# Split-precision stick-breaking scores in spare weight-tile columns, with re-timed gate loads, key scaling, convolution taps and output norm around the delta rule

A Trainium2 kernel in raw Bass, reviewed for correctness before it was run.

## The reference

~~~python
import jax, jax.numpy as jnp
from jax import lax
import numpy as np
D_MODEL = 1024
BATCH = 1
SEQ = 512
DEPTH = 1
SB_HEADS = 8
SB_HEAD_DIM = 64
SB_BLOCK = 128
DN_HEADS = 4
DN_KEY_DIM = 128
DN_VALUE_DIM = 128
DN_CONV = 4
DN_CHUNK = 64
D_FF = 2816
N_MOD = 9
EPS = 1e-6
SB_W = SB_HEADS * SB_HEAD_DIM
DN_QK_W = DN_HEADS * DN_KEY_DIM
DN_V_W = DN_HEADS * DN_VALUE_DIM
IN_SPLITS = (SB_W, SB_W, SB_W, DN_QK_W, DN_QK_W, DN_V_W, DN_V_W, DN_HEADS, DN_HEADS, D_MODEL, D_MODEL)
IN_WIDTH = 3 * SB_W + 2 * DN_QK_W + 2 * DN_V_W + 2 * DN_HEADS + 2 * D_MODEL
kernel_name = "hybrid_stickbreak_gdn_macaron_adaln"
def rms_norm(x, gain):
    xf = x.astype(jnp.float32)
    y = xf * lax.rsqrt(jnp.mean(xf * xf, axis=-1, keepdims=True) + EPS)
    return (y * gain.astype(jnp.float32)).astype(x.dtype)
def l2_norm(x):
    xf = x.astype(jnp.float32)
    return xf * lax.rsqrt(jnp.sum(xf * xf, axis=-1, keepdims=True) + EPS)
def modulate(x, shift, scale):
    return x * (1.0 + scale) + shift
def swiglu(u, w_in, w_out):
    a, b = jnp.split(u @ w_in, 2, axis=-1)
    return (jax.nn.silu(a) * b) @ w_out
def causal_depthwise_conv(x, w):
    k = w.shape[0]
    return lax.conv_general_dilated(
        x, w[:, None, :].astype(x.dtype), window_strides=(1,), padding=[(k - 1, 0)],
        dimension_numbers=("NWC", "WIO", "NWC"), feature_group_count=x.shape[-1])
def stick_breaking_attention(q, k, v):
    seq = q.shape[2]
    scale = SB_HEAD_DIM ** -0.5
    outs = []
    for blk in range(seq // SB_BLOCK):
        start = blk * SB_BLOCK
        end = start + SB_BLOCK
        qb = q[:, :, start:end]
        kb = k[:, :, :end]
        vb = v[:, :, :end]
        z = jnp.einsum("bhqd,bhkd->bhqk", qb, kb, preferred_element_type=jnp.float32) * scale
        t_pos = start + jnp.arange(SB_BLOCK)[:, None]
        s_pos = jnp.arange(end)[None, :]
        causal = s_pos < t_pos
        log_beta = jax.nn.log_sigmoid(z)
        log_keep = jnp.where(causal, jax.nn.log_sigmoid(-z), 0.0)
        later = lax.cumsum(log_keep, axis=3, reverse=True) - log_keep
        w = jnp.where(causal, jnp.exp(log_beta + later), 0.0)
        outs.append(jnp.einsum("bhqk,bhkd->bhqd", w.astype(v.dtype), vb))
    return jnp.concatenate(outs, axis=2)
def gated_delta_rule_chunked(q, k, v, g, beta):
    bsz, seq, nh, dk = q.shape
    dv = v.shape[-1]
    c = DN_CHUNK
    n = seq // c
    f32 = jnp.float32
    q = q.astype(f32) * (dk ** -0.5)
    chunk = lambda a: a.astype(f32).transpose(0, 2, 1, 3).reshape(bsz, nh, n, c, a.shape[-1])
    q, k, v = chunk(q), chunk(k), chunk(v)
    g = jnp.cumsum(g.astype(f32).transpose(0, 2, 1).reshape(bsz, nh, n, c), axis=-1)
    beta = beta.astype(f32).transpose(0, 2, 1).reshape(bsz, nh, n, c)
    kb = k * beta[..., None]
    vb = v * beta[..., None]
    incl = jnp.tril(jnp.ones((c, c), dtype=bool))
    strict = jnp.tril(jnp.ones((c, c), dtype=bool), -1)
    diff = g[..., :, None] - g[..., None, :]
    decay = jnp.where(incl, jnp.exp(jnp.where(incl, diff, 0.0)), 0.0)
    lower = jnp.where(strict, jnp.einsum("bhnid,bhnjd->bhnij", kb, k) * decay, 0.0)
    rhs = jnp.concatenate([vb, kb * jnp.exp(g)[..., None]], axis=-1)
    sol = lax.linalg.triangular_solve(lower, rhs, left_side=True, lower=True, unit_diagonal=True)
    u, w = sol[..., :dv], sol[..., dv:]
    a_qk = jnp.where(incl, jnp.einsum("bhnid,bhnjd->bhnij", q, k) * decay, 0.0)
    def step(state, inp):
        q_c, k_c, u_c, w_c, g_c, a_c = inp
        v_new = u_c - jnp.matmul(w_c, state)
        o = jnp.matmul(q_c * jnp.exp(g_c)[..., None], state) + jnp.matmul(a_c, v_new)
        g_last = g_c[..., -1]
        k_dec = k_c * jnp.exp(g_last[..., None] - g_c)[..., None]
        state = state * jnp.exp(g_last)[..., None, None] + jnp.einsum("bhcd,bhce->bhde", k_dec, v_new)
        return state, o
    xs = tuple(jnp.moveaxis(a, 2, 0) for a in (q, k, u, w, g, a_qk))
    state0 = jnp.zeros((bsz, nh, dk, dv), f32)
    _, o = lax.scan(step, state0, xs)
    o = jnp.moveaxis(o, 0, 2).reshape(bsz, nh, seq, dv)
    return o.transpose(0, 2, 1, 3)
def hybrid_mixer(u, w_in, g_q_sb, g_k_sb, w_conv, a_log, dt_bias, g_dn_out, w_up_sb, w_up_dn, w_out):
    bsz, seq, _ = u.shape
    offsets = [int(o) for o in np.cumsum(IN_SPLITS)[:-1]]
    (q_sb, k_sb, v_sb, q_dn, k_dn, v_dn, z_dn, b_dn, a_dn, r_sb, r_dn) = jnp.split(u @ w_in, offsets, axis=-1)
    to_heads = lambda t: t.reshape(bsz, seq, SB_HEADS, SB_HEAD_DIM)
    q_a = rms_norm(to_heads(q_sb), g_q_sb).transpose(0, 2, 1, 3)
    k_a = rms_norm(to_heads(k_sb), g_k_sb).transpose(0, 2, 1, 3)
    v_a = to_heads(v_sb).transpose(0, 2, 1, 3)
    y_sb = stick_breaking_attention(q_a, k_a, v_a)
    y_sb = y_sb.transpose(0, 2, 1, 3).reshape(bsz, seq, SB_W) @ w_up_sb
    qkv = jax.nn.silu(causal_depthwise_conv(jnp.concatenate([q_dn, k_dn, v_dn], axis=-1), w_conv))
    q_b, k_b, v_b = jnp.split(qkv, [DN_QK_W, 2 * DN_QK_W], axis=-1)
    q_b = l2_norm(q_b.reshape(bsz, seq, DN_HEADS, DN_KEY_DIM))
    k_b = l2_norm(k_b.reshape(bsz, seq, DN_HEADS, DN_KEY_DIM))
    v_b = v_b.reshape(bsz, seq, DN_HEADS, DN_VALUE_DIM)
    beta = jax.nn.sigmoid(b_dn.astype(jnp.float32))
    g = -jnp.exp(a_log.astype(jnp.float32)) * jax.nn.softplus(a_dn.astype(jnp.float32) + dt_bias.astype(jnp.float32))
    o = gated_delta_rule_chunked(q_b, k_b, v_b, g, beta)
    o = rms_norm(o, g_dn_out) * jax.nn.silu(z_dn.reshape(bsz, seq, DN_HEADS, DN_VALUE_DIM).astype(jnp.float32))
    y_dn = o.reshape(bsz, seq, DN_V_W).astype(u.dtype) @ w_up_dn
    merged = jax.nn.sigmoid(r_sb) * y_sb + jax.nn.sigmoid(r_dn) * y_dn
    return merged @ w_out
def setup_inputs(seed: int = 0) -> dict:
    key = jax.random.key(seed)
    ks = jax.random.split(key, 24)
    nrm = lambda k, shape, fan_in: jax.random.normal(k, shape, jnp.float32) * (fan_in ** -0.5)
    gain = lambda k, shape: 1.0 + 0.02 * jax.random.normal(k, shape, jnp.float32)
    dt = jnp.exp(jax.random.uniform(ks[14], (DEPTH, DN_HEADS), jnp.float32, np.log(1e-3), np.log(1e-1)))
    return {
        "x": jax.random.normal(ks[0], (BATCH, SEQ, D_MODEL), jnp.float32),
        "c": jax.random.normal(ks[1], (BATCH, D_MODEL), jnp.float32),
        "w_ada": nrm(ks[2], (DEPTH, D_MODEL, N_MOD * D_MODEL), D_MODEL),
        "b_ada": 0.02 * jax.random.normal(ks[3], (DEPTH, N_MOD * D_MODEL), jnp.float32),
        "g_ffn1": gain(ks[4], (DEPTH, D_MODEL)),
        "w_ffn1_in": nrm(ks[5], (DEPTH, D_MODEL, 2 * D_FF), D_MODEL),
        "w_ffn1_out": nrm(ks[6], (DEPTH, D_FF, D_MODEL), D_FF),
        "g_mix": gain(ks[7], (DEPTH, D_MODEL)),
        "w_in": nrm(ks[8], (DEPTH, D_MODEL, IN_WIDTH), D_MODEL),
        "g_q_sb": gain(ks[9], (DEPTH, SB_HEAD_DIM)),
        "g_k_sb": gain(ks[10], (DEPTH, SB_HEAD_DIM)),
        "w_conv": nrm(ks[11], (DEPTH, DN_CONV, 2 * DN_QK_W + DN_V_W), DN_CONV),
        "a_log": jnp.log(jax.random.uniform(ks[12], (DEPTH, DN_HEADS), jnp.float32, 1.0, 16.0)),
        "dt_bias": dt + jnp.log(-jnp.expm1(-dt)),
        "g_dn_out": gain(ks[13], (DEPTH, DN_VALUE_DIM)),
        "w_up_sb": nrm(ks[15], (DEPTH, SB_W, D_MODEL), SB_W),
        "w_up_dn": nrm(ks[16], (DEPTH, DN_V_W, D_MODEL), DN_V_W),
        "w_out": nrm(ks[17], (DEPTH, D_MODEL, D_MODEL), D_MODEL),
        "g_ffn2": gain(ks[18], (DEPTH, D_MODEL)),
        "w_ffn2_in": nrm(ks[19], (DEPTH, D_MODEL, 2 * D_FF), D_MODEL),
        "w_ffn2_out": nrm(ks[20], (DEPTH, D_FF, D_MODEL), D_FF),
    }
def reference(x, c, w_ada, b_ada, g_ffn1, w_ffn1_in, w_ffn1_out, g_mix, w_in, g_q_sb, g_k_sb, w_conv,
              a_log, dt_bias, g_dn_out, w_up_sb, w_up_dn, w_out, g_ffn2, w_ffn2_in, w_ffn2_out):
    h = x
    cond = jax.nn.silu(c)
    for l in range(DEPTH):
        mod = cond @ w_ada[l] + b_ada[l]
        sh1, sc1, gt1, sh2, sc2, gt2, sh3, sc3, gt3 = [m[:, None, :] for m in jnp.split(mod, N_MOD, axis=-1)]
        u = modulate(rms_norm(h, g_ffn1[l]), sh1, sc1)
        h = h + 0.5 * gt1 * swiglu(u, w_ffn1_in[l], w_ffn1_out[l])
        u = modulate(rms_norm(h, g_mix[l]), sh2, sc2)
        h = h + gt2 * hybrid_mixer(u, w_in[l], g_q_sb[l], g_k_sb[l], w_conv[l], a_log[l], dt_bias[l],
                                   g_dn_out[l], w_up_sb[l], w_up_dn[l], w_out[l])
        u = modulate(rms_norm(h, g_ffn2[l]), sh3, sc3)
        h = h + 0.5 * gt3 * swiglu(u, w_ffn2_in[l], w_ffn2_out[l])
    return h.astype(x.dtype)
_drawn_inputs = setup_inputs
def setup_inputs(seed=0):
    import zlib
    import numpy as np
    out = dict(_drawn_inputs(seed))
    spreads = {}
    factors = {'g_ffn1': 6.603,
     'g_mix': 5.443,
     'g_q_sb': 32.003,
     'g_k_sb': 32.314,
     'g_dn_out': 24.198,
     'g_ffn2': 21.437}
    for name, (base, spread) in spreads.items():
        noise = np.random.default_rng([zlib.crc32(name.encode()), seed]).standard_normal(out[name].shape)
        drawn = base * np.exp(spread * noise) if base else spread * noise
        out[name] = __import__('jax').numpy.asarray(drawn.astype(out[name].dtype))
    for name, factor in factors.items():
        out[name] = (out[name] * factor).astype(out[name].dtype)
    return out
~~~

## The kernel before

This version passed the check below.

Parts that the change does not touch are left out, as marked.

~~~python
from contextlib import ExitStack
import concourse.bass as bass
from concourse import mybir
P = 128
S = 512
D = 1024
KD = D // P
FF = 2816
KF = FF // P
HALF = KF // 2
SBH, SBD = 8, 64
DNH = 4
NB = S // P
TAPS = 4
EPS = 1e-6
MODS = 9
PIECE = 256
EARLY = 2 * D // PIECE
LATE = 2 * KD
RAW = 4
ROUNDS = (MODS * KD - LATE) // 4
ROUND_AT = (0, 1, 4, 5, 2, 3) + tuple(range(6, ROUNDS))
MOD_ROUNDS = (0, 4, 6, ROUNDS - 2, ROUNDS)
PIECES = {2: (0,), 3: (1, 2), 4: (3,), 17: (4, 5), 18: (6, 7, 8), 19: (9, 10, 11, 12), 20: (13, 14, 15, 16), 21: (17, 18, 19)}
OUT_PIECE = 20
LAST_PIECE = OUT_PIECE + 4 * (D // P - 1)
FIRST = 4
F1_IN = KD - FIRST
F1_OUT = F1_IN + 2 * KF
SB_IN = F1_OUT + 2 * KD
DN_IN = SB_IN + 12
MERGE = DN_IN + 17 + 2 * KD
W_OUT = MERGE + KD
F2_IN = W_OUT + KD
F2_OUT = F2_IN + 2 * KF
UNITS = F2_OUT + 2 * KD
COL_DN = 3 * 512
COL_BA = COL_DN + 4 * 512
COL_RSB = COL_BA + 8
COL_RDN = COL_RSB + D
MIXED = [("ba", 0)] + [m for h in range(4) for m in (("conv", 1 + h), ("conv", 9 + h))] \
    + [("conv", 5 + h) for h in range(4)] + [("z", h) for h in range(4)] + [("gate", g) for g in range(16)]
PAIR_0 = 2
HIDDEN = -1.0e30
Z_0 = MIXED.index(("z", 0))
FILL_0 = Z_0 + 1
QUAD = KD // 2
FULL_STEPS = KD, KD // 2
MIX_0, MIX_LAST = (5, 5), (17, KF - 1)
MIX_PS = ("p1", "p5", "p6", "p3", "p4")
FIRST_STEPS = ("a_rest", "s2", "s4", "s2_lo", "s4_lo")
MIX_STEPS = ("a_top+", "c11", "a_rest+", "s2+", "c12", "s4+", "s2_lo+", "s4_lo+", "c22", "c21")
LAST_STEPS = ("a_top+", "c11", "c12", "c22", "c21")
FIRST_COPIES = ("t1", "t3", "t2", "t4", "s2", "s4")
MIX_COPIES = ("a_top+", "x1", "z5", "s3", "x2", "s2+", "s4+", "x3")
LAST_COPIES = ("a_top+", "x1", "z5", "s3", "x2", "x3")
WEIGHT_SUMS = ("s3", "s1")
OUT_PS = ("p1", "p2", "p5", "p6", "p3", "p4")
OUT_STEPS = ("s3", "s1", "s2", "s4", "c11", "s2_lo", "s3_lo", "s4_lo", "c12", "c22", "c21", "gated0", "gated1")
OUT_COPIES = ("x1", "s2", "s3", "z5", "s4", "x2", "x3")
OUT_TOKENS = ("f12", "f11", "t0", "f22", "t2", "t1", "f21", "t3", "lo0", "lo2", "lo1", "lo3")
HB = P // 2
ROWS = KD // 4
QB = P // 4
JOIN = 5
CONVS = [d for kind, d in MIXED if kind == "conv"]
SHADOW = {"keep": 18, "weights": 3, "y": 3}
FILL = {"silu": 12, "l2": 8, "start": 8, "prep": 10, "inv0": 2, "norm": 4, "level": 4, "join": 1, "solve": 2, "solved": 5, "step": 1, "carry": 1,
        "last": 2}
LAST_MIX_STEP = MIX_LAST[0] // 2
# ... lines 71 to 85 left out
def filler(step):
    class Fill:
        chunks, unit = 0, FILL_0
        def __call__(self, point):
            self.chunks += FILL[point]
            while self.unit < len(MIXED) and self.chunks >= KD:
                step(self.unit)
                self.unit, self.chunks = self.unit + 1, self.chunks - KD
        def rest(self, leave=0):
            while self.unit < len(MIXED) - leave:
                step(self.unit)
# ... lines 97 to 147 left out
def build(nc, x, c, w_ada, b_ada, g_ffn1, w_ffn1_in, w_ffn1_out, g_mix, w_in, g_q_sb, g_k_sb, w_conv,
          a_log, dt_bias, g_dn_out, w_up_sb, w_up_dn, w_out, g_ffn2, w_ffn2_in, w_ffn2_out, out):
    f32, f32r = mybir.dt.float32, mybir.dt.float32r
    ALU, ACT = mybir.AluOpType, mybir.ActivationFunctionType
# ... lines 152 to 158 left out
    with ExitStack() as ctx:
        def sb(name, shape, dt=f32, stack=ctx):
            return stack.enter_context(nc.sbuf_tensor(name, shape, dt))[tuple(slice(None) for _ in shape)]
        def sem(name):
            return ctx.enter_context(nc.semaphore(name))
# ... lines 164 to 290 left out
        kept = nc.dram_tensor("kept_gates", (2 * KD, P, S), f32, kind="Internal").ap()
        v_new = ssq[:, :].rearrange("p (h e) -> p h e", h=DNH)
        out_nat_cols = out[0].rearrange("(b p) n -> p b n", p=P)
        region = [ctx.enter_context(nc.psum_tensor(f"region{r}", [P, 3 * S], f32)) for r in range(2)]
        tail = ctx.enter_context(nc.psum_tensor("tail", [P, 2 * S], f32))
        def bank(b):
            t, k = (region[b // 3], b % 3) if b < 6 else (tail, b - 6)
            return t[:, k * S:(k + 1) * S]
        raw_tiles = raw.rearrange("p s k n -> p (s k) n")
        wh_tiles, wl_tiles = (t.rearrange("p s k n -> p (s k) n") for t in (w_hi, w_lo))
        def late(s):
            return (SB_IN, F2_IN)[s - 1]
        acc_all = ada_acc.rearrange("p n e -> p (n e)")
        halves = slice(0, S // 2), slice(S // 2, S)
        t_hi = (t1_hi_0, t2_hi_0, t3_hi, tuple(t4_hi_0)), (t1_hi, t2_hi, t3_hi, (t4_front[0], t4_back_hi))
        t_lo = (t1_lo_0, t2_lo_0, t3_lo_0, tuple(t4_lo_0)), (t1_lo, t2_lo, t3_lo, (t4_front[1], t4_back_lo))
        full, t_sum = (full_0, full_1), (t_sum_0, t_sum_1)
        def pieces(t, n):
            if n < 3:
                return [t[:, :, :]]
            return [t[:, 0:QUAD // 2, :], t[:, QUAD // 2:QUAD, :]]
        def token_parts(ts, n):
            return ts[n] if n == 3 else [ts[n][:, :, :]]
# ... lines 314 to 435 left out
        SH, SC, GT = [0, 3, 6], [1, 4, 7], [2, 5, 8]
        OFF = [0, 512, 1024, 896]
        WID = [S - P * j for j in range(NB)]
# ... lines 439 to 441 left out
        def _(sp):
# ... lines 443 to 501 left out
            for n, g in enumerate((g_q_sb, g_k_sb)):
                for half in range(2):
                    sp.dma_start(vec2_rows[49 + n:50 + n, half * SBD:half * SBD + SBD], g).then_inc(rates_in, 16)
            for n, g in enumerate((a_log, dt_bias)):
                sp.dma_start(alog_dt[:, n, :], g[0].partition_broadcast(P)).then_inc(rates_in, 16)
# ... lines 507 to 542 left out
            for n in range(SB_IN, F2_IN):
# ... lines 544 to 548 left out
                if MERGE + 2 <= n < MERGE + KD:
                    sp.wait_ge(part_ready, 2 * (n - MERGE - 1))
                    stored(sp, n + 1 - MERGE + KD)
                    load_gates(n - MERGE)
                load_next(n, 0, 0)
                if n == W_OUT:
                    sp.wait_ge(unit_done, W_OUT)
                if n in (MERGE, MERGE + 1) or W_OUT <= n < W_OUT + 6:
                    q = LAST_PIECE + (n - MERGE if n < W_OUT else 2 + n - W_OUT)
                    load_piece(q, piece_slot(q), q % 4)
                if n == MERGE:
                    stored(sp, KD + 2)
                    sp.wait_ge(uw_ps, NB)
                    load_gates(0)
                    load_gates(1)
            sp.wait_ge(early_ps, EARLY + 2)
            for phase, steps in ((F2_IN, KF // 2), (F2_OUT, KD // 2)):
                for i in laps(sp, steps, 3 if phase == F2_IN else steps, 1 if phase == F2_IN else 0):
                    for u in range(4):
                        load_next(phase, i, u)
# ... lines 569 to 571 left out
        def _(pool):
# ... lines 573 to 588 left out
            for half, base, sign in ((mean_64[:, 0:SBD], SBD - 1, -1), (mean_64[:, SBD:P], -SBD, 1)):
                pool.affine_select(out=half, in_=half, compare_op=ALU.is_ge, fill=0.0, base=base,
                                   pattern=[[0, SBD]], channel_multiplier=sign).then_inc(masks, 1)
            triangle(incl[:, :], 0, -1, ALU.is_ge).then_inc(masks, 1)
            triangle(upto[:, :], 0, 1, ALU.is_ge).then_inc(masks, 1)
# ... lines 594 to 608 left out
            pool.wait_ge(u_lo_ready, 3 * KD)
            pool.memset(pad[:, :, 0:TAPS - 1], 0.0).then_inc(zeroed, 1)
            pool.wait_ge(y_ps, SBH // 2)
            pool.wait_ge(conv_step, 48)
            m, sums = sys_t[:, 1, 0, :], sys_t[:, 1, 1, 0:HB]
# ... lines 614 to 651 left out
        def _(act):
            def split_hi(phase, i, u):
# ... lines 654 to 662 left out
                if is_static(n) and n == KD + 1:
                    act.wait_ge(first_done, 1)
                act.activation(w_hi[:, slot % 2, 0:k, :], raw[:, slot, 0:k, :], ACT.Copy).then_inc(hi_ready, 1)
            def squares(s, o, k):
                act.wait_ge(h_ready, KD * s + o + 1)
# ... lines 668 to 734 left out
            def mixed_pair(f, phase, i, jj):
# ... lines 736 to 747 left out
                if not last:
                    act.wait_ge(unit_done, n + 1)
                    act.activation(w_hi[:, mix_a[f], low_half, :], raw[:, next_a, low_half, :], ACT.Copy).then_inc(hi_ready, 1)
                act.wait_ge(mix_ps, product_done(f, i, jj, "p5"))
                act.wait_ge(g_lo_ready, KF * f + j)
# ... lines 753 to 757 left out
                if last:
                    act.activation(w_hi[:, mix_a[f], rest_of_a[f], :], raw[:, next_a, rest_of_a[f], :], ACT.Copy).then_inc(hi_ready, 1)
                else:
                    sum_hi(f, i, jj + 1, "s2")
# ... lines 762 to 868 left out
            def qk_inverse_root(r):
                act.wait_ge(qk_stat, r + 1)
                if r >= 2:
                    act.wait_ge(qk_ready, r - 1)
                inverse_root((ssq, rstd)[r % 2][:, :], r % 4, qk_root, r)
            act.wait_ge(u_lo_ready, 3 * KD)
            for n in range(12):
# ... lines 876 to 889 left out
                if n < 8:
                    if n >= 2:
                        act.wait_ge(qk_stat, n - 1)
                    act.wait_ge(proj_ready, n + 1)
                    act.activation(work[:, n % 2, :], sb_T[:, n, :], ACT.Square).then_inc(qk_sq, 1)
                    act.wait_ge(qk_sq, n + 1)
                    act.activation(sq_half(att_hi, n), work[:, n % 2, :], ACT.Copy).then_inc(half_hi, 1)
                if 2 <= n < 10:
                    qk_inverse_root(n - 2)
            act.activation(neg_incl[:, :], incl[:, :], ACT.Copy, scale=-1.0).then_inc(tri_ready, 1)
            act.activation(hide[:, :], incl[:, :], ACT.Copy, scale=HIDDEN).then_inc(tri_ready, 1)
            act.activation(ident_r[:, :], ident[:, :], ACT.Copy).then_inc(tri_ready, 1)
            def mixed(m):
                kind, d = MIXED[m]
                if m:
                    split_hi(DN_IN + m + 2, 0, 0)
                act.wait_ge(unit_done, DN_IN + m + 1)
                b = bank(6 + m % 2)
                if kind == "ba":
                    act.activation(ab_T[:, :], b[0:4 * DNH, :], ACT.Copy).then_inc(proj_ready, 1)
                elif kind == "conv":
                    n = CONVS.index(d)
                    if n < 2:
                        act.wait_ge(zeroed, 1)
                    else:
                        act.wait_ge(conv_step, 4 * (n - 1))
                    act.activation(pad[:, n % 2, TAPS - 1:], b, ACT.Copy).then_inc(proj_ready, 1)
                elif kind == "z":
                    act.activation(z_gate[:, d, :], b, ACT.Copy).then_inc(proj_ready, 1)
# ... lines 919 to 937 left out
            for p in range(SBH // 2):
                both = (2 * p, 2 * p + 1)
                act.wait_ge(z_ps, p + 1)
                if p:
                    act.wait_ge(y_ps, p)
# ... lines 943 to 947 left out
                    act.activation(att_a[:, h % 2, :], att_a[:, h % 2, :], ACT.Ln, bias=1.0).then_inc(soft_step, 1)
                mixed(pair_unit(p, 0))
                for h in both:
                    act.wait_ge(keep_ready, NB * (h + 1))
                    act.activation(att_hi[:, h % 2, :], att_a[:, h % 2, :], ACT.Copy).then_inc(half_hi, 1)
                mixed(pair_unit(p, 1))
                for h in both:
                    act.wait_ge(logw_ps, h + 1)
                    act.activation(att_a[:, h % 2, :], region[h % 2][:, 0:1280], ACT.Exp).then_inc(attw_ready, 1)
                act.wait_ge(y_ps, p + 1)
                act.activation(ysb_hi[:, p, :], region[0][:, 0:S], ACT.Copy).then_inc(y_hi_ready, 1)
                mixed(pair_unit(p, 2))
            act.wait_ge(gate_ps, 2)
            gsum = bank(5)[:, 0:NB * DNH].rearrange("p (b h) -> p b h", b=NB)
            act.activation(small["gsum"], gsum, ACT.Copy).then_inc(gate_act, 1)
            act.activation(small["gexp"], gsum, ACT.Exp).then_inc(gate_act, 1)
            fill = filler(mixed)
            act.wait_ge(conv_step, 48)
            for r in range(8):
# ... lines 967 to 1003 left out
            for pair in range(NB // 2):
# ... lines 1005 to 1035 left out
                        .then_inc(cross_copied, 1)
                fill("level")
                fill("join")
                for b in both:
                    act.wait_ge(cross_corr, b + 1)
                    for h in range(DNH):
                        ins = act.activation(prod[:, b % 2, h], k_dn[:, b, h], ACT.Copy,
                                             scale=small["gexp"][:, b, h:h + 1])
                    ins.then_inc(k_scaled, 1)
                    act.wait_ge(k_scaled, 2 * b + 1)
                    for h in range(DNH):
                        ins = act.activation(k_dn[:, b, h], k_dn[:, b, h], ACT.Copy,
                                             scale=small["kdec"][:, b, h:h + 1])
                    ins.then_inc(k_scaled, 1)
                fill("solve")
                for b in both:
                    act.wait_ge(uw_ps, b + 1)
                    for h in range(DNH):
                        ins = act.activation(v_dn[:, b, h], region[b % 2][:, h * P:(h + 1) * P], ACT.Copy,
# ... lines 1055 to 1068 left out
                                   ACT.Copy).then_inc(o_ready, 1)
            fill("last")
            act.wait_ge(on_stat, NB)
            inverse_root(flat(k_dn, NB - 1), stat_bank(NB - 1), on_root, NB - 1)
            fill.rest(2)
            act.wait_ge(on_gated, NB)
            for h in range(DNH):
                act.activation(ydn_hi[:, h, :], conv[:, 8 + h, :], ACT.Copy).then_inc(ydn_hi_ready, 1)
            fill.rest()
            act.wait_ge(branch_lo, DNH)
            def sigmoids(i, oo):
                act.wait_ge(gates_in[oo % 2], 32 * (2 * i + oo // 2 + 1))
                act.activation(gates[:, oo % 2], gates[:, oo % 2], ACT.Sigmoid).then_inc(sig_ready, 1)
            sigmoids(0, 0)
            for i in range(2):
                for oo in range(4):
                    o = 4 * i + oo
                    split_hi(MERGE, i, oo + 2)
                    if o + 1 < KD:
# ... lines 1088 to 1155 left out
        def _(dve):
            def split_lo(phase, i, u):
                n = phase + 4 * i + u
                if is_static(i) and n >= UNITS:
# ... lines 1160 to 1162 left out
                if is_static(n) and n == DN_IN:
                    dve.tensor_tensor(w_hi[:, slot % 2, 0:k, 2 * DNH:4 * DNH], raw[:, slot, 0:k, 0:2 * DNH],
                                      w_hi[:, slot % 2, 0:k, 0:2 * DNH].bitcast(f32), ALU.subtract).then_inc(lo_ready, 1)
                    return
                dve.tensor_tensor(w_lo[:, slot % 2, 0:k, :], raw[:, slot, 0:k, :],
                                  w_hi[:, slot % 2, 0:k, :].bitcast(f32), ALU.subtract).then_inc(lo_ready, 1)
            def ada_row(q, slot, place, n):
                row = ROWS * place + n
# ... lines 1171 to 1234 left out
            def evict(n):
                dve.wait_ge(unit_done, SB_IN + n + 1)
                dve.wait_ge(rstd_ready, 2)
                dve.tensor_tensor(sb_T[:, n, :], bank(6 + n), rstd[:, :], ALU.mult).then_inc(late_ready, 1)
            def norm(s):
                step = 4 + 3 * (s - 1)
# ... lines 1241 to 1642 left out
            dve.wait_ge(vec_ready, 3)
            dve.tensor_scalar(qk_gain[:, 0:1], vec2[:, 49:50], SBD ** -0.5, None, ALU.mult).then_inc(mod_step, 1)
            dve.tensor_copy(qk_gain[:, 1:2], vec2[:, 50:51]).then_inc(mod_step, 1)
            dve.wait_ge(mod_step, 2)
            dve.tensor_tensor(neg_rest[:, :], ident[:, :], upto[:, :], ALU.subtract).then_inc(tri_ready, 1)
            for n in range(12):
# ... lines 1649 to 1655 left out
                if n < 8:
                    dve.wait_ge(half_hi, n + 1)
                    dve.tensor_tensor(sq_low(n), work[:, n % 2, :], sq_half(att_hi, n).bitcast(f32), ALU.subtract)\
                        .then_inc(half_lo, 1)
                if n == 2:
                    split_lo(SB_IN, 0, 5)
                if 2 <= n < 10:
                    r = n - 2
                    rs = (ssq, rstd)[r % 2]
                    dve.wait_ge(qk_root, 2 * r + 2)
                    newton(rs[:, :], r % 4, att_a[:, 0, 0:S], qk_rs, r)
                    dve.scalar_tensor_tensor(sb_T[:, r, :], sb_T[:, r, :], qk_gain[:, r % 2:r % 2 + 1],
                                             rs[:, :], ALU.mult, ALU.mult).then_inc(qk_ready, 1)
            def mixed(m):
                split_lo(DN_IN + m + 2, 0, 0)
                convolve(m)
            def convolve(m):
                kind, d = MIXED[m]
                if kind != "conv":
                    return
                n, cc = CONVS.index(d), conv_chunk(d)
                dve.wait_ge(proj_ready, 12 + m + 1)
                for t in range(TAPS):
                    tap = vec2[:, 12 * t + cc:12 * t + cc + 1]
                    if t == 0:
                        ins = dve.tensor_scalar(conv[:, cc, :], pad[:, n % 2, 0:S], tap, None, ALU.mult)
                    else:
                        dve.wait_ge(conv_step, 4 * n + t)
                        ins = dve.scalar_tensor_tensor(conv[:, cc, :], pad[:, n % 2, t:t + S], tap, conv[:, cc, :],
                                                       ALU.mult, ALU.add)
                    ins.then_inc(conv_step, 1)
            mixed(0)
            def blocks(t):
                return t.unsqueeze(1).to_broadcast([P, NB, DNH])
            dve.wait_ge(gate_ps, 1)
            ab = bank(3)[:, 0:NB * 2 * DNH].rearrange("p (b c) -> p b c", b=NB)
            dve.wait_ge(rates_in, 16 * 8)
            dve.wait_ge(gate_act, 1)
            dve.tensor_tensor(small["a"], ab[:, :, DNH:], blocks(alog_dt[:, 1, :]), ALU.add).then_inc(gate_dve, 1)
            dve.wait_ge(gate_dve, 1)
            dve.scalar_tensor_tensor(small["abs"], small["a"], -1.0, small["a"], ALU.mult, ALU.max).then_inc(gate_dve, 1)
            dve.tensor_scalar(small["neg_beta"], small["beta"], -1.0, None, ALU.mult).then_inc(gate_dve, 1)
            dve.wait_ge(gate_act, 4)
            dve.wait_ge(gate_dve, 2)
# ... lines 1700 to 1709 left out
            def later_blocks(h):
                e = h % 2
                for n, j in enumerate((2, 1, 0)):
                    mine = att_a[:, e, OFF[j] + P:OFF[j] + WID[j]]
                    dve.wait_ge(keep_ready, NB * h + n + 1)
                    dve.tensor_tensor(mine, mine, att_a[:, e, OFF[j + 1]:OFF[j + 1] + WID[j + 1]], ALU.add)\
                        .then_inc(keep_ready, 1)
            def keep_low(h):
                e = h % 2
                dve.wait_ge(half_hi, SBH + h + 1)
                dve.tensor_tensor(att_lo[:, e, :], att_a[:, e, :], att_hi[:, e, :].bitcast(f32), ALU.subtract)\
                    .then_inc(half_lo, 1)
            for p in range(SBH // 2):
                keep(2 * p)
                later_blocks(2 * p)
                keep(2 * p + 1)
                split_lo(DN_IN + pair_unit(p, 0) + 2, 0, 0)
                later_blocks(2 * p + 1)
                keep_low(2 * p)
                keep_low(2 * p + 1)
                convolve(pair_unit(p, 0))
                mixed(pair_unit(p, 1))
                dve.wait_ge(y_hi_ready, p + 1)
                dve.tensor_tensor(ysb_lo[:, p, :], region[0][:, 0:S], ysb_hi[:, p, :].bitcast(f32), ALU.subtract)\
                    .then_inc(y_lo_ready, 1)
                mixed(pair_unit(p, 2))
            fill = filler(mixed)
            tmp = prod[:, 0].rearrange("p h e -> p (h e)")
            for m in range(DNH):
                fill("l2" if m else "silu")
                for r in (2 * m, 2 * m + 1):
                    rs, cc = flat(link, r % 2), L2[r]
                    dve.wait_ge(l2_root, 4 * m + r % 2 + 3)
                    newton(rs, r % 4, tmp, l2_rs, r)
                    dve.scalar_tensor_tensor(conv[:, cc, :], conv[:, cc, :], float(P) ** -0.5 if cc < 4 else 1.0,
                                             rs, ALU.mult, ALU.mult).then_inc(l2_ready, 1)
            fill("start")
            def output_norm(b):
                dve.wait_ge(on_root, b + 3 if b < 2 else 2 * b + 2)
                newton(flat(k_dn, b), stat_bank(b), flat(v_dn, b), on_rs, b)
                o_b = conv[:, 8:12, b * P:(b + 1) * P]
                dve.wait_ge(o_ready, b + 1)
                dve.scalar_tensor_tensor(o_b, o_b, vec2[:, 48:49], k_dn[:, b], ALU.mult, ALU.mult)\
                    .then_inc(on_scaled, 1)
                dve.wait_ge(on_scaled, b + 1)
                dve.wait_ge(z_silu, 1)
                dve.tensor_tensor(o_b, o_b, z_gate[:, :, b * P:(b + 1) * P], ALU.mult).then_inc(on_gated, 1)
            for pair in range(NB // 2):
                both = (2 * pair, 2 * pair + 1)
                for b in both:
# ... lines 1760 to 1846 left out
                for b in both:
                    e = b % 2
                    dve.wait_ge(cross_corr, b + 1)
                    dve.tensor_scalar(inv_t[0:HB, e, :, HB:P], tiles64(region[e][0:HB, S + DNH * HB:2 * S]),
                                      -1.0, None, ALU.mult).then_inc(cross_ready, 1)
                if pair:
                    output_norm(1)
# ... lines 1854 to 1880 left out
                    if b < NB - 1:
                        dve.wait_ge(ds_ps, b + 1)
                        dve.wait_ge(state_ready, b)
                        for h in range(DNH):
                            ins = dve.scalar_tensor_tensor(state[:, h], state[:, h], small["glast"][:, b, h:h + 1],
                                                           region[e][:, S + h * P:S + (h + 1) * P],
                                                           ALU.mult, ALU.add)
                        ins.then_inc(state_ready, 1)
            fill("last")
            output_norm(NB - 1)
            fill.rest(2)
            for h in range(DNH):
                dve.wait_ge(ydn_hi_ready, h + 1)
                dve.tensor_tensor(ydn_lo[:, h, :], conv[:, 8 + h, :], ydn_hi[:, h, :].bitcast(f32),
                                  ALU.subtract).then_inc(branch_lo, 1)
            fill.rest()
            last_piece(0)
            stored(dve, 2 * KD)
            with dve.Fori(0, 2) as i:
                for oo in range(4):
                    e, o = oo % 2, 4 * i + oo
                    dve.wait_ge(branch_lo, DNH + o)
                    dve.wait_ge(sig_ready, o + 1)
                    dve.wait_ge(unit_done, MERGE + o + 1)
                    dve.tensor_tensor(ssq[:, :], gates[:, e, 0, :], bank(2 * e), ALU.mult).then_inc(part_ready, 1)
                    dve.tensor_tensor(rstd[:, :], gates[:, e, 1, :], bank(2 * e + 1), ALU.mult).then_inc(part_ready, 1)
# ... lines 1907 to 1931 left out
        def _(pe):
            def unit(phase, i, u, b, x_hi, x_lo, x0=0, w0=0, k=KD, start=True, stop=True, ready=None):
                slot = (phase + u) % 2
                if ready is None and k >= KD:
# ... lines 1936 to 1946 left out
                return ins
            def unit_by_halves(phase, i, u, b, x_hi, x_lo, x0, k, start, stop, between=None):
                slot = (phase + u) % 2
                pe.wait_ge(hi_ready, phase + 4 * i + u + 1)
# ... lines 1951 to 1993 left out
            def late_units(s, banks):
# ... lines 1995 to 2008 left out
                for u in (2, 3):
                    unit(phase, 0, u, banks[u], u_hi, u_lo, k=4, stop=False,
                         ready=lambda k: pe.wait_ge(u_lo_ready, normed + k + 1))
                for u, ks in ((2, (4,)), (3, (4,)), (2, (5,)), (3, (5,)), (2, (6, 7)), (3, (6, 7))):
                    for k in ks:
                        ins = unit(phase, 0, u, banks[u], u_hi, u_lo, x0=k, w0=k, k=1, start=False, stop=k == KD - 1,
                                   ready=lambda n: pe.wait_ge(u_lo_ready, normed + k + 1))
                        if k == KD - 1:
                            ins.then_inc(unit_done, 1)
# ... lines 2018 to 2076 left out
            def ffn_out(s, f, phase, after):
# ... lines 2078 to 2080 left out
                for i in laps(pe, KD // 2, 1, 1) if f == 0 else range(1):
                    for oo in range(2):
# ... lines 2083 to 2092 left out
                        unit(phase, i, 2 * oo + 1, 6 + oo, g_hi, g_lo, x0=HALF, k=HALF, start=False,
                             ready=silu_chunks if first else None).then_inc(unit_done, 1)
                        if last:
                            shift_totals(1)
# ... lines 2097 to 2182 left out
            def qk_statistics(r):
                pe.wait_ge(half_hi, r + 1)
                if r >= 4:
                    pe.wait_ge(qk_rs, 3 * (r - 4) + 1)
                pe.matmul(bank(r % 4), mean_64r[:, :], sq_half(att_hi, r), start=True, stop=False)
                pe.wait_ge(half_lo, r + 1)
                pe.matmul(bank(r % 4), mean_64r[:, :], sq_low(r), start=False, stop=True).then_inc(qk_stat, 1)
            late_units(1, (6, 7, 4, 5))
            for n in range(4, 12):
                pe.wait_ge(proj_ready, n - 3 if n < 6 else n - 1)
                unit_by_halves(SB_IN, 0, n, query_bank(n), u_hi, u_lo, 0, KD, True, True,
                               between=qk_statistics if n == 4 else None).then_inc(unit_done, 1)
                if n == 5:
                    pe.wait_ge(proj_ready, 4)
                    ada_totals(2)
                if n < 10:
                    qk_statistics(n - 2)
            def mixed(m, k0=0, k1=KD):
                if k0 == 0:
                    pe.wait_ge(proj_ready, 12 + m - 1)
# ... lines 2203 to 2205 left out
            def narrow():
                pe.wait_ge(proj_ready, 12 - 1)
                pe.wait_ge(lo_ready, DN_IN + 1)
                for k in range(KD):
                    both = w_hi[:, DN_IN % 2, k, 0:4 * DNH]
# ... lines 2211 to 2221 left out
                ins.then_inc(vt_ps, 1)
            pe.wait_ge(qk_rs, 3 * 8)
            pe.wait_ge(proj_ready, 13)
            for b in range(NB):
                ins = pe.matmul(bank(3)[:, 8 * b:8 * b + 8], ab_T[:, b * P:(b + 1) * P], pick[:, :],
                                start=True, stop=True)
            ins.then_inc(gate_ps, 1)
            def scores(p):
                pe.wait_ge(y_lo_ready, p)
                for j in range(NB):
                    for e in range(2):
                        rows_h = slice(SBD * e, SBD * e + SBD)
                        pe.matmul(region[e][:, OFF[j]:OFF[j] + WID[j]], sb_T[rows_h, 2 * p + 1, j * P:(j + 1) * P],
                                  sb_T[rows_h, 2 * p, j * P:S], start=j < 3, stop=j != 1)
                for e in range(2):
                    for j in (0, 2):
                        pe.matmul(region[e][:, OFF[j]:OFF[j] + P], ident_r[:, :], hide[:, :],
                                  start=False, stop=False, skip_group_check=True)
                    pair_1_3 = region[e][:, OFF[1]:OFF[1] + 2 * WID[1]].rearrange("p (a c) -> p a c", a=2)[:, :, 0:P]
                    ins = pe.matmul(pair_1_3, ident_r[:, :], hide[:, :].unsqueeze(1).to_broadcast([P, 2, P]),
                                    start=False, stop=False, skip_group_check=True)
                ins.then_inc(z_ps, 1)
            def log_weights(h, part):
                e = h % 2
# ... lines 2246 to 2259 left out
            mixed(1)
            pe.wait_ge(qk_ready, 8)
            pe.wait_ge(v_nat_ready, NB)
            pe.wait_ge(tri_ready, 4)
            pe.wait_ge(gate_act, 1)
            pe.wait_ge(gate_dve, 1)
            for p in range(SBH // 2):
                both = (2 * p, 2 * p + 1)
                scores(p)
                shadow("keep")
                for h in both:
                    pe.wait_ge(half_hi, SBH + h + 1)
                    log_weights(h, att_hi)
                for h in both:
                    pe.wait_ge(half_lo, SBH + h + 1)
                    log_weights(h, att_lo).then_inc(logw_ps, 1)
                shadow("weights")
                pe.wait_ge(attw_ready, 2 * p + 2)
                for j in range(NB):
                    for h in both:
                        e = h % 2
                        ins = pe.matmul(region[0][SBD * e:SBD * e + SBD, j * P:S], v_nat[:, j, SBD * h:SBD * h + SBD],
                                        att_a[:, e, OFF[j]:OFF[j] + WID[j]], start=j == 0, stop=j == NB - 1)
                ins.then_inc(y_ps, 1)
                shadow("y")
            done = [0]
            def fill(point, chunks=None):
                for _ in range(FILL[point] if chunks is None else chunks):
                    m, k = FILL_0 + done[0] // KD, done[0] % KD
                    if m < len(MIXED):
                        mixed(m, k, k + 1)
                        done[0] += 1
            pe.wait_ge(y_lo_ready, SBH // 2)
            pe.wait_ge(gate_dve, 5)
            pe.matmul(bank(5)[:, 0:NB * DNH], upto[:, :], small["g"].rearrange("p b h -> p (b h)"),
# ... lines 2295 to 2329 left out
            for pair in range(NB // 2):
# ... lines 2331 to 2427 left out
                    pe.wait_ge(cross_copied, b + 1)
                    for h in range(DNH):
                        ins = pe.matmul(region[e][0:HB, S + (DNH + h) * HB:S + (DNH + h + 1) * HB], prod[HB:P, e, h, 0:HB],
                                        inv_t[HB:P, e, h, HB:P], start=True, stop=True)
                    ins.then_inc(cross_corr, 1)
                fill("solve")
                for b in both:
                    e = b % 2
                    pe.wait_ge(cross_ready, b + 1)
                    pe.wait_ge(k_scaled, 2 * b + 1)
                    for h in range(DNH):
                        pe.matmul(region[e][:, h * P:(h + 1) * P], inv_t[:, e, h], v_dn[:, b, h], start=True, stop=True)
                    for h in range(DNH):
                        ins = pe.matmul(region[e][:, S + h * P:S + (h + 1) * P], prod[:, e, h], inv_t[:, e, h],
                                        start=True, stop=True)
                    ins.then_inc(uw_ps, 1)
                fill("solved")
                for b in both:
                    e, cols = b % 2, slice(b * P, (b + 1) * P)
# ... lines 2447 to 2456 left out
                    pe.wait_ge(att_ready, b + 1)
                    for h in range(DNH if b else 0):
                        pe.matmul(region[e][:, h * P:(h + 1) * P], state[:, h], conv[:, h, cols],
                                  start=h == 0, stop=False)
                    fill("step")
                    if b == NB - 1:
                        output_statistics(b - 1)
                    pe.wait_ge(v_new_ready, b + 1)
                    if b < NB - 1:
                        pe.wait_ge(k_scaled, 2 * b + 2)
                        for h in range(DNH):
                            ins = pe.matmul(region[e][:, S + h * P:S + (h + 1) * P], k_dn[:, b, h], v_new[:, h],
                                            start=True, stop=True)
                        ins.then_inc(ds_ps, 1)
                    for h in range(DNH):
                        ins = pe.matmul(region[e][:, h * P:(h + 1) * P], v_new[:, h], att_t[:, e, h],
                                        start=b == 0 and h == 0, stop=h == DNH - 1)
                    ins.then_inc(o_ps, 1)
            fill("last")
# ... lines 2476 to 2479 left out
            for i in range(2):
                for oo in range(4):
# ... lines 2482 to 2485 left out
                    unit(MERGE, i, oo, 2 * e + 1, ydn_hi, ydn_lo, w0=4, k=4,
                         ready=(lambda k: pe.wait_ge(branch_lo, k + 1)) if o == 0 else None).then_inc(unit_done, 1)
            for o in range(KD):
                pe.wait_ge(h_ready, 2 * KD + o - 1)
                if o == KD - 1:
                    shift_parts(2)
                unit(W_OUT, 0, o, 6 + o % 2, m_hi, m_lo,
                     ready=(lambda k: pe.wait_ge(branch_lo, DNH + k + 1)) if o == 0 else None).then_inc(unit_done, 1)
            shift_totals(2)
            ada_totals(3)
# ... lines 2496 to 2519 left out
            def mixed_out(i):
# ... lines 2521 to 2542 left out
                unit_by_halves(F2_OUT, i, 3, 7, g_hi, g_lo, HALF, HALF, False, True,
                               between=lambda half: transpose_out(o, 0) if half == 0 else None).then_inc(unit_done, 1)
            ffn_out(2, 1, F2_OUT, transpose_last)
            for i in range(1, KD // 2):
# ... lines 2547 to 2554 left out
_INS = ["x", "c", "w_ada", "b_ada", "g_ffn1", "w_ffn1_in", "w_ffn1_out", "g_mix", "w_in", "g_q_sb", "g_k_sb", "w_conv",
        "a_log", "dt_bias", "g_dn_out", "w_up_sb", "w_up_dn", "w_out", "g_ffn2", "w_ffn2_in", "w_ffn2_out"]
def kernel(**inputs):
# ... lines 2558 to 2562 left out
    for name in _INS:
        a = np.ascontiguousarray(inputs[name])
        arrays[f"in_{name}"] = a
        args.append(nc.dram_tensor(f"in_{name}", a.shape, mybir.dt.from_np(a.dtype), kind="ExternalInput").ap())
    out = nc.dram_tensor("out_h", (1, S, D), mybir.dt.float32, kind="ExternalOutput").ap()
# ... lines 2568 to 2571 left out
~~~

## The change

The score matmuls of the stick-breaking attention move from plain fp32 operands to three f32r products of high and low halves, as the weight units already do. The halves of one head pair's queries and keys sit in the part of `w_hi` and `w_lo` past the first `KD` chunks, and each pair's halves are prepared while the previous pair finishes. The same change loads the first merge gates two units earlier, scales the keys of both blocks before the in-place decay, fills the last output norm with weight splits, and preloads the sigmoid table.

~~~diff
--- before.py
+++ after.py
@@ -300,8 +300,14 @@
         wh_tiles, wl_tiles = (t.rearrange("p s k n -> p (s k) n") for t in (w_hi, w_lo))
         def late(s):
             return (SB_IN, F2_IN)[s - 1]
         acc_all = ada_acc.rearrange("p n e -> p (n e)")
+        def beyond(w, n):
+            return w[:, n, KD:KD + 4, :].rearrange("p k n -> p (k n)")
+        def half_split(p, n):
+            return SBH + 4 * p + n + 1
+        def head_split(h):
+            return SBH + 2 * (h // 2 + 1) + h + 1
         halves = slice(0, S // 2), slice(S // 2, S)
         t_hi = (t1_hi_0, t2_hi_0, t3_hi, tuple(t4_hi_0)), (t1_hi, t2_hi, t3_hi, (t4_front[0], t4_back_hi))
         t_lo = (t1_lo_0, t2_lo_0, t3_lo_0, tuple(t4_lo_0)), (t1_lo, t2_lo, t3_lo, (t4_front[1], t4_back_lo))
         full, t_sum = (full_0, full_1), (t_sum_0, t_sum_1)
@@ -555,9 +561,9 @@
                     sp.wait_ge(unit_done, W_OUT)
                 if n in (MERGE, MERGE + 1) or W_OUT <= n < W_OUT + 6:
                     q = LAST_PIECE + (n - MERGE if n < W_OUT else 2 + n - W_OUT)
                     load_piece(q, piece_slot(q), q % 4)
-                if n == MERGE:
+                if n == MERGE - 2:
                     stored(sp, KD + 2)
                     sp.wait_ge(uw_ps, NB)
                     load_gates(0)
                     load_gates(1)
@@ -898,8 +904,15 @@
                     qk_inverse_root(n - 2)
             act.activation(neg_incl[:, :], incl[:, :], ACT.Copy, scale=-1.0).then_inc(tri_ready, 1)
             act.activation(hide[:, :], incl[:, :], ACT.Copy, scale=HIDDEN).then_inc(tri_ready, 1)
             act.activation(ident_r[:, :], ident[:, :], ACT.Copy).then_inc(tri_ready, 1)
+            def scores_hi(p):
+                act.wait_ge(qk_ready, 2 * p + 2)
+                if p:
+                    act.wait_ge(z_ps, p)
+                for n in range(2):
+                    act.activation(beyond(w_hi, n), sb_T[:, 2 * p + n, :], ACT.Copy).then_inc(half_hi, 1)
+            scores_hi(0)
             def mixed(m):
                 kind, d = MIXED[m]
                 if m:
                     split_hi(DN_IN + m + 2, 0, 0)
@@ -953,8 +966,10 @@
                 mixed(pair_unit(p, 1))
                 for h in both:
                     act.wait_ge(logw_ps, h + 1)
                     act.activation(att_a[:, h % 2, :], region[h % 2][:, 0:1280], ACT.Exp).then_inc(attw_ready, 1)
+                if p < SBH // 2 - 1:
+                    scores_hi(p + 1)
                 act.wait_ge(y_ps, p + 1)
                 act.activation(ysb_hi[:, p, :], region[0][:, 0:S], ACT.Copy).then_inc(y_hi_ready, 1)
                 mixed(pair_unit(p, 2))
             act.wait_ge(gate_ps, 2)
@@ -1041,9 +1056,10 @@
                     for h in range(DNH):
                         ins = act.activation(prod[:, b % 2, h], k_dn[:, b, h], ACT.Copy,
                                              scale=small["gexp"][:, b, h:h + 1])
                     ins.then_inc(k_scaled, 1)
-                    act.wait_ge(k_scaled, 2 * b + 1)
+                for b in both:
+                    act.wait_ge(k_scaled, 4 * pair + b % 2 + 1)
                     for h in range(DNH):
                         ins = act.activation(k_dn[:, b, h], k_dn[:, b, h], ACT.Copy,
                                              scale=small["kdec"][:, b, h:h + 1])
                     ins.then_inc(k_scaled, 1)
@@ -1074,8 +1090,9 @@
             act.wait_ge(on_gated, NB)
             for h in range(DNH):
                 act.activation(ydn_hi[:, h, :], conv[:, 8 + h, :], ACT.Copy).then_inc(ydn_hi_ready, 1)
             fill.rest()
+            act.preload_act_table_set("sigmoid_and_others")
             act.wait_ge(branch_lo, DNH)
             def sigmoids(i, oo):
                 act.wait_ge(gates_in[oo % 2], 32 * (2 * i + oo // 2 + 1))
                 act.activation(gates[:, oo % 2], gates[:, oo % 2], ACT.Sigmoid).then_inc(sig_ready, 1)
@@ -1668,15 +1685,15 @@
                                              rs[:, :], ALU.mult, ALU.mult).then_inc(qk_ready, 1)
             def mixed(m):
                 split_lo(DN_IN + m + 2, 0, 0)
                 convolve(m)
-            def convolve(m):
+            def convolve(m, taps=range(TAPS)):
                 kind, d = MIXED[m]
                 if kind != "conv":
                     return
                 n, cc = CONVS.index(d), conv_chunk(d)
                 dve.wait_ge(proj_ready, 12 + m + 1)
-                for t in range(TAPS):
+                for t in taps:
                     tap = vec2[:, 12 * t + cc:12 * t + cc + 1]
                     if t == 0:
                         ins = dve.tensor_scalar(conv[:, cc, :], pad[:, n % 2, 0:S], tap, None, ALU.mult)
                     else:
@@ -1684,8 +1701,16 @@
                         ins = dve.scalar_tensor_tensor(conv[:, cc, :], pad[:, n % 2, t:t + S], tap, conv[:, cc, :],
                                                        ALU.mult, ALU.add)
                     ins.then_inc(conv_step, 1)
             mixed(0)
+            def scores_lo(p):
+                if p:
+                    dve.wait_ge(z_ps, p)
+                for n in range(2):
+                    dve.wait_ge(half_hi, half_split(p, n))
+                    dve.tensor_tensor(beyond(w_lo, n), sb_T[:, 2 * p + n, :], beyond(w_hi, n).bitcast(f32), ALU.subtract)\
+                        .then_inc(half_lo, 1)
+            scores_lo(0)
             def blocks(t):
                 return t.unsqueeze(1).to_broadcast([P, NB, DNH])
             dve.wait_ge(gate_ps, 1)
             ab = bank(3)[:, 0:NB * 2 * DNH].rearrange("p (b c) -> p b c", b=NB)
@@ -1715,9 +1740,9 @@
                     dve.tensor_tensor(mine, mine, att_a[:, e, OFF[j + 1]:OFF[j + 1] + WID[j + 1]], ALU.add)\
                         .then_inc(keep_ready, 1)
             def keep_low(h):
                 e = h % 2
-                dve.wait_ge(half_hi, SBH + h + 1)
+                dve.wait_ge(half_hi, head_split(h))
                 dve.tensor_tensor(att_lo[:, e, :], att_a[:, e, :], att_hi[:, e, :].bitcast(f32), ALU.subtract)\
                     .then_inc(half_lo, 1)
             for p in range(SBH // 2):
                 keep(2 * p)
@@ -1727,12 +1752,19 @@
                 later_blocks(2 * p + 1)
                 keep_low(2 * p)
                 keep_low(2 * p + 1)
                 convolve(pair_unit(p, 0))
-                mixed(pair_unit(p, 1))
+                split_lo(DN_IN + pair_unit(p, 1) + 2, 0, 0)
+                if p < SBH // 2 - 1:
+                    convolve(pair_unit(p, 1), (0, 1))
+                    scores_lo(p + 1)
+                else:
+                    convolve(pair_unit(p, 1))
                 dve.wait_ge(y_hi_ready, p + 1)
                 dve.tensor_tensor(ysb_lo[:, p, :], region[0][:, 0:S], ysb_hi[:, p, :].bitcast(f32), ALU.subtract)\
                     .then_inc(y_lo_ready, 1)
+                if p < SBH // 2 - 1:
+                    convolve(pair_unit(p, 1), (2, 3))
                 mixed(pair_unit(p, 2))
             fill = filler(mixed)
             tmp = prod[:, 0].rearrange("p h e -> p (h e)")
             for m in range(DNH):
@@ -1743,11 +1775,13 @@
                     newton(rs, r % 4, tmp, l2_rs, r)
                     dve.scalar_tensor_tensor(conv[:, cc, :], conv[:, cc, :], float(P) ** -0.5 if cc < 4 else 1.0,
                                              rs, ALU.mult, ALU.mult).then_inc(l2_ready, 1)
             fill("start")
-            def output_norm(b):
+            def output_norm(b, between=None):
                 dve.wait_ge(on_root, b + 3 if b < 2 else 2 * b + 2)
                 newton(flat(k_dn, b), stat_bank(b), flat(v_dn, b), on_rs, b)
+                if between:
+                    between()
                 o_b = conv[:, 8:12, b * P:(b + 1) * P]
                 dve.wait_ge(o_ready, b + 1)
                 dve.scalar_tensor_tensor(o_b, o_b, vec2[:, 48:49], k_dn[:, b], ALU.mult, ALU.mult)\
                     .then_inc(on_scaled, 1)
@@ -1886,10 +1920,9 @@
                                                            region[e][:, S + h * P:S + (h + 1) * P],
                                                            ALU.mult, ALU.add)
                         ins.then_inc(state_ready, 1)
             fill("last")
-            output_norm(NB - 1)
-            fill.rest(2)
+            output_norm(NB - 1, lambda: fill.rest(2))
             for h in range(DNH):
                 dve.wait_ge(ydn_hi_ready, h + 1)
                 dve.tensor_tensor(ydn_lo[:, h, :], conv[:, 8 + h, :], ydn_hi[:, h, :].bitcast(f32),
                                   ALU.subtract).then_inc(branch_lo, 1)
@@ -2227,13 +2260,16 @@
                                 start=True, stop=True)
             ins.then_inc(gate_ps, 1)
             def scores(p):
                 pe.wait_ge(y_lo_ready, p)
+                pe.wait_ge(half_hi, half_split(p, 1))
+                pe.wait_ge(half_lo, half_split(p, 1))
                 for j in range(NB):
-                    for e in range(2):
-                        rows_h = slice(SBD * e, SBD * e + SBD)
-                        pe.matmul(region[e][:, OFF[j]:OFF[j] + WID[j]], sb_T[rows_h, 2 * p + 1, j * P:(j + 1) * P],
-                                  sb_T[rows_h, 2 * p, j * P:S], start=j < 3, stop=j != 1)
+                    for n, (keys, queries) in enumerate(((w_hi, w_hi), (w_hi, w_lo), (w_lo, w_hi))):
+                        for e in range(2):
+                            rows_h = slice(SBD * e, SBD * e + SBD)
+                            pe.matmul(region[e][:, OFF[j]:OFF[j] + WID[j]], beyond(keys, 1)[rows_h, j * P:(j + 1) * P],
+                                      beyond(queries, 0)[rows_h, j * P:S], start=j < 3 and n == 0, stop=j != 1 and n == 2)
                 for e in range(2):
                     for j in (0, 2):
                         pe.matmul(region[e][:, OFF[j]:OFF[j] + P], ident_r[:, :], hide[:, :],
                                   start=False, stop=False, skip_group_check=True)
@@ -2267,12 +2303,12 @@
                 both = (2 * p, 2 * p + 1)
                 scores(p)
                 shadow("keep")
                 for h in both:
-                    pe.wait_ge(half_hi, SBH + h + 1)
+                    pe.wait_ge(half_hi, head_split(h))
                     log_weights(h, att_hi)
                 for h in both:
-                    pe.wait_ge(half_lo, SBH + h + 1)
+                    pe.wait_ge(half_lo, head_split(h))
                     log_weights(h, att_lo).then_inc(logw_ps, 1)
                 shadow("weights")
                 pe.wait_ge(attw_ready, 2 * p + 2)
                 for j in range(NB):
@@ -2433,9 +2469,9 @@
                 fill("solve")
                 for b in both:
                     e = b % 2
                     pe.wait_ge(cross_ready, b + 1)
-                    pe.wait_ge(k_scaled, 2 * b + 1)
+                    pe.wait_ge(k_scaled, 4 * pair + b % 2 + 1)
                     for h in range(DNH):
                         pe.matmul(region[e][:, h * P:(h + 1) * P], inv_t[:, e, h], v_dn[:, b, h], start=True, stop=True)
                     for h in range(DNH):
                         ins = pe.matmul(region[e][:, S + h * P:S + (h + 1) * P], prod[:, e, h], inv_t[:, e, h],
@@ -2462,9 +2498,9 @@
                     if b == NB - 1:
                         output_statistics(b - 1)
                     pe.wait_ge(v_new_ready, b + 1)
                     if b < NB - 1:
-                        pe.wait_ge(k_scaled, 2 * b + 2)
+                        pe.wait_ge(k_scaled, 4 * pair + 2 + b % 2 + 1)
                         for h in range(DNH):
                             ins = pe.matmul(region[e][:, S + h * P:S + (h + 1) * P], k_dn[:, b, h], v_new[:, h],
                                             start=True, stop=True)
                         ins.then_inc(ds_ps, 1)
~~~

## The check

The check is the build for the chip, then a run in the instruction-level simulator with its race detector on. The run must end, and the outputs must be finite and agree with the reference within bounds. The ways it can end:

A. it passes
B. a data race: two accesses to the same memory (SBUF, PSUM or DRAM) that nothing orders, a PSUM bank conflict among them
C. a semaphore race: a wait that different increments can meet, or an increment or clear that is not ordered with a wait and can change what the wait sees
D. deadlock or hang: instructions wait on each other for ever, whether the build finds the cycle, the simulator stops, or the run times out
E. NaN or inf turns up in an output or on the way
F. wrong values: finite, but they differ from the reference by more than the check allows
G. a read of memory that was never written or still holds another tile's data, or an access out of bounds
H. the build refuses the kernel: no space, an operand or instruction that the hardware rules do not allow, or a check of the builder such as low-precision accumulation
I. the chip stops the program with an error

## The review, before the run

**Count of `half_hi` and `half_lo`.** The q/k statistics raise each to 8. ACT then issues q0, k0 (9, 10), heads 0 and 1 (11, 12), q1, k1 (13, 14), heads 2 and 3 (15, 16), and so on up to heads 6 and 7 (23, 24).
- `half_split(p, n)` gives 9 and 10, 13 and 14, 17 and 18, 21 and 22.
- `head_split(h)` gives 11, 12, 15, 16, 19, 20, 23, 24.
- DVE issues its low halves in the same order, so PE's waits on `half_lo` use the same formulas correctly.
- In the code shown, one engine alone raises each semaphore. A left-out line that still counts from `2 * SBH` would break this; every visible wait was updated.

**The `beyond` buffers.** Queries are in slot 0 and keys in slot 1, matching `sb_T[:, 2 * p + n, :]` and the old operand order.
- ACT's overwrite for pair p+1 and DVE's overwrite both wait `z_ps` at p+1. That semaphore rises on the last hide matmul of `scores(p)`, and PE finishes matmuls in order.
- DVE's read of the `w_hi` half for pair p precedes that point, because `scores(p)` waits for `half_lo`.
- Units from `SB_IN` to `W_OUT` touch chunks 0 to 7 only. The `F1_OUT` units with `k=HALF` finish before `qk_ready` can reach 2.
- The view needs twelve chunks per slot, and the allocation is left out. Eleven would be enough for `HALF`, so this stays an assumption.

**PSUM groups.** `start=j < 3 and n == 0` clears each bank once. Block j=3 shares a bank with j=1. Its first product finds its bits cleared by j=1's start and overwrites, and its next two products add. The stop flag falls only on the third product, and never for j=1, as before. The two heads write different regions.

**Numerics.** Query values are near 4 and key values near 32, so scores are near 1000. If f32r keeps about 12 bits, the dropped low-by-low term is near 2e-5 absolute, comparable to fp32 rounding.

**Deadlock in the pair loop.** DVE's `scores_lo(p + 1)` needs ACT's `scores_hi(p + 1)`. That follows the weight exponentials, which need `logw_ps`, which needs `keep_low`, already issued. ACT's next `pad` write into the slot waits until all four taps are counted. Taps 2 and 3 run after `y_hi_ready`, which ACT has already given by then. Tap 2 waits `4 * n + 2`, which is right after two taps.

**`k_scaled`.** Pair 0 gives products 1, 2 and decays 3, 4; pair 1 gives 5, 6, 7, 8. PE's waits are 1, 2, 5, 6 for the products and 3, 4, 7 for the decays. ACT's own wait protects the in-place write of `k_dn`.

**Gate loads.** `MERGE - 2` is gate unit 14. Gates 0 to 9 should be copied by then, so `stored(sp, KD + 2)` can be met. SP then blocks on `uw_ps` at 4. Fill work on PE before that point stays within units already loaded, so no cycle appears.

The load now overlaps the last delta-rule steps, so `sp.wait_ge(uw_ps, NB)` must be the true release of whatever `gates` shares memory with. `prod` and `inv_t` fit, being last read by the matmuls that raise `uw_ps`. The output norm keeps its scratch in `v_dn` and `k_dn`. This is the place that deserves the least trust, since the allocation is not shown.

**Output norm.** `fill.rest(2)` now runs between the Newton step and the scaling. ACT does its own `fill.rest(2)` before waiting for `on_gated`, so the two engines do not wait on each other.

**Build.** The f32r operands start at partitions 0 and 64 with 64 rows, and each output covers all 128 partitions. `preload_act_table_set` is taken to exist, and its set name is a shipped one.

Chances: A 79%, B 6%, C 2%, D 3%, E 1%, F 3%, G 2%, H 4%, I 0%.

Forecast: A

## The result

The version passed the check. It also gave the right result on a Trainium2 chip.

## Which parts matter

Each of these was run through the same check:

- the change without its part at lines 1747 to 2235 (from `def output_norm(b):`) of the kernel before: passed the check
- the change without its part at lines 2271 to 2466 (from `pe.wait_ge(half_hi, SBH + h + 1)`) of the kernel before: failed with a data race ("RaceCondition: Single-core race (core 0) / READ(att_hi) without proper synchronization with prior op WRITE(att_hi) which is Activation instruction #360, but this READ is only synchronized with Activation instructions through #359. / Prior Instruction I-1820 : ACT Activation wait:S[keep_ready]>=4 out=[dt.float32r@att_hi_set:[[2560, 128], [1, 1280]]] in=[dt.float32@att_a_set:[[2560, 128], [1, 1280]], 0, 1, 0] func=ActivationFunctionType.Copy  update:S[half_hi]++1")

## Why

**Recounted `half_hi` and `half_lo`.** The q/k statistics leave both at 8. ACT then adds, per pair, two score halves and two head splits:
- pair 0: 9, 10 and 11, 12
- pair 1: 13, 14 and 15, 16
- and so on up to 24

DVE raises `half_lo` in the same order. `half_split(p, n)` gives 9, 10, 13, 14 and so on. `head_split(h)` gives 11, 12, 15, 16 and so on.

A run decides this place. With the part from line 2271 to 2466 left out, `pe.wait_ge(half_hi, SBH + h + 1)` came back. For head 0 it asks for 9, yet `scores(0)` has already waited for 10, so it holds nothing back. The tool reported a race on `att_hi`. Its writer waits `keep_ready` at 4, which is `NB * (h + 1)` for h = 0. That is head 0's split, increment 11, and nothing ordered the read after it.

**Reuse of the columns behind `beyond`.** `scores_hi(p)` and `scores_lo(p)` wait `z_ps` at p, which rises at the end of `scores(p - 1)`. That function waits `half_lo` at `half_split(p - 1, 1)`, so DVE's read of the old `w_hi` half is past too. ACT has also passed `act.wait_ge(z_ps, p + 1)` before it prepares the next pair. Preparing it before that point without a wait would overwrite operands still in use (not run).

**PSUM groups.** Block j = 3 starts at column 896, in the bank that j = 1 opened at 512. `start=j < 3 and n == 0` therefore clears that bank once. The Trainium skill's page "PSUM — Partial Sum Buffer" says a start clears bits over the whole bank, and a matmul without it overwrites where the bit is clear and adds where it is set. So j = 3's first product overwrites and the other two add. Without `and n == 0`, each product with j < 3 would discard the one before it (not run).

**Split convolution.** Two taps leave `conv_step` at 4n + 2, which is what tap 2 waits for. ACT's write two units later into that `pad` slot waits `4 * (n - 1)` with its own n, which counts all four taps.

**`k_scaled`.** Both products now come before both decays. Pair 0 gives products 1, 2 and decays 3, 4; pair 1 gives 5, 6 and 7, 8. The new PE waits are 1, 2, 5, 6 and 3, 4, 7. The old wait `2 * b + 2` asks for 2 at b = 0, which block 1's product meets before the decay at 3. These waits were reverted in the failing run too, but its report names only `att_hi`. Whether another wait, such as `v_new_ready`, would have covered the decay is not shown.

**Scores and output norm.** Lines 1747 to 2235 hold the `output_norm` change and the rewrite of `scores`. The change without them passed as well. So the halves are counted and overwritten in order even when no score matmul reads them, and both forms of the scores meet the bounds.

**Not settled.** The allocations of `w_hi`, `w_lo` and `gates` are not shown. The passing check says the earlier gate loads end and raise no reported race, but the code above does not show which buffers `uw_ps` protects. The width of f32r and the error margin are not shown. Neither part left out covers the early gate loads, the table preload or the split convolution, so each of those alone is not run.

## On a chip

The version also gave the right result on a Trainium2 chip, so for that run nothing stays open; one right result does not bound how an ordering error might show under other timing. The new table preload is one point to watch on hardware, since the Trainium skill's page "ScalarE: Activation LUTs" says a function missing from the active set writes wrong values without a fault, though it adds that a pass of the compiler back end normally puts a load before every activation that needs one.

## The review in hindsight

The forecast was right. The step that decided it was the count of `half_hi` as one sequence, "q0, k0 (9, 10), heads 0 and 1 (11, 12), q1, k1 (13, 14)", checked against `half_split` and `head_split` with the remark that "every visible wait was updated". The run with the old PE waits confirms that this recount carries the change: it fails with a race on `att_hi`.

The `k_scaled` count was also worked out with numbers; it and the reading of the shared bank for j = 3 agree with the code.

Two steps were thinner. For the earlier gate load the review states that "Fill work on PE before that point stays within units already loaded, so no cycle appears" without adding up any fill chunks. The pass bears the conclusion out, but no argument stands behind it. The error estimate rests on "If f32r keeps about 12 bits", a width marked as conditional and supported by nothing shown. The place it trusted least, the release of the memory behind `gates`, raised no report.

## What to carry to other kernels

When new increments are slipped into a semaphore that already has waits, list all increments in issue order and recompute every wait on every engine. A stale threshold may already be met by an unrelated increment, as the run with the old `SBH + h + 1` waits showed with a race on `att_hi`. When one product becomes several in a PSUM bank shared by two blocks whose accumulation groups are open at once in the same quadrants, check that in each round of use only the first matmul in that bank carries the start flag, that it covers every partition the others write, and that the two blocks use different columns.
